# A change to a kernel

A Trainium2 kernel in Tile. Each change is traced through the code before it is run; then its result is given, and at the end why.

## The inputs

From the reference program:

~~~python
D_MODEL = 1024
BATCH = 1
SEQ = 512
DEPTH = 2
GRID_W = 64
CTX_LEN = 256
N_EVEN = (DEPTH + 1) // 2
N_ODD = DEPTH // 2
N_SUB = 3
D_FF = 2816
HEAD_DIM = 64
NA_HEADS = 12
NA_WIN_ROWS = 8
NA_WIN_COLS = 16
NA_QCOL_BLOCK = 16
NA_KCOL_BLOCK = 32
NA_W = NA_HEADS * HEAD_DIM
FNET_GROUPS = 4
FNET_GROUP_DIM = 64
FNET_W = FNET_GROUPS * FNET_GROUP_DIM
IN_EVEN = 3 * NA_W + FNET_W
MIX_EVEN = NA_W + FNET_W
GQA_Q_HEADS = 8
GQA_KV_HEADS = 2
GQA_Q_W = GQA_Q_HEADS * HEAD_DIM
GQA_KV_W = GQA_KV_HEADS * HEAD_DIM
SGU_GROUPS = 4
SGU_CHUNK = 128
SGU_GROUP_DIM = 128
SGU_W = SGU_GROUPS * SGU_GROUP_DIM
IN_ODD = GQA_Q_W + 2 * GQA_KV_W + 2 * SGU_W
MIX_ODD = GQA_Q_W + SGU_W
Q_BLOCK = 128
ROPE_THETA = 10000.0
EPS = 1e-6
NEG_INF = -1e30
kernel_name = "hybrid_natten_fnet_gqa_sgu_macaron_dit"
_drawn_inputs = setup_inputs
def setup_inputs(seed: int = 0) -> dict:
    key = jax.random.key(seed)
    ks = jax.random.split(key, 20)
    D = D_MODEL
    def nrm(k, shape, scale):
        return jax.random.normal(k, shape, jnp.float32) * scale
    return {
        "x": nrm(ks[0], (BATCH, SEQ, D), 1.0),
        "c": nrm(ks[1], (BATCH, D), 1.0),
        "ctx": nrm(ks[2], (BATCH, CTX_LEN, D), 1.0),
        "c_ctx": nrm(ks[3], (D,), 1.0),
        "norm_g": 1.0 + nrm(ks[4], (DEPTH, N_SUB, D), 0.02),
        "w_mod": nrm(ks[5], (DEPTH, D, N_SUB * 3 * D), 0.5 * D ** -0.5),
        "b_mod": nrm(ks[6], (DEPTH, N_SUB * 3 * D), 0.02),
        "ffn_w_gu": nrm(ks[7], (DEPTH, 2, D, 2 * D_FF), D ** -0.5),
        "ffn_w_down": nrm(ks[8], (DEPTH, 2, D_FF, D), D_FF ** -0.5),
        "w_in_ab": nrm(ks[9], (N_EVEN, D, IN_EVEN), D ** -0.5),
        "w_out_ab": nrm(ks[10], (N_EVEN, MIX_EVEN, D), MIX_EVEN ** -0.5),
        "qk_g_a": 1.0 + nrm(ks[11], (N_EVEN, 2, HEAD_DIM), 0.02),
        "rpb_a": nrm(ks[12], (N_EVEN, NA_HEADS, 2 * NA_WIN_ROWS - 1, 2 * NA_WIN_COLS - 1), 0.05),
        "w_in_cd": nrm(ks[13], (N_ODD, D, IN_ODD), D ** -0.5),
        "w_out_cd": nrm(ks[14], (N_ODD, MIX_ODD, D), MIX_ODD ** -0.5),
        "qk_g_d": 1.0 + nrm(ks[15], (N_ODD, 2, HEAD_DIM), 0.02),
        "v_g_c": 1.0 + nrm(ks[16], (N_ODD, SGU_W), 0.02),
        "w_s_c": nrm(ks[17], (N_ODD, SGU_GROUPS, SGU_CHUNK, SGU_CHUNK), SGU_CHUNK ** -0.5),
        "b_s_c": 1.0 + nrm(ks[18], (N_ODD, SGU_GROUPS, SGU_CHUNK), 0.02),
    }
def setup_inputs(seed=0):
    import zlib
    import numpy as np
    out = dict(_drawn_inputs(seed))
    spreads = {}
    factors = {'ctx': 2.768,
     'norm_g': 6.658,
     'qk_g_a': 8.0,
     'rpb_a': 26.195,
     'qk_g_d': 23.169,
     'v_g_c': 37.985,
     'b_s_c': 40.829}
    for name, (base, spread) in spreads.items():
        noise = np.random.default_rng([zlib.crc32(name.encode()), seed]).standard_normal(out[name].shape)
        drawn = base * np.exp(spread * noise) if base else spread * noise
        out[name] = __import__('jax').numpy.asarray(drawn.astype(out[name].dtype))
    for name, factor in factors.items():
        out[name] = (out[name] * factor).astype(out[name].dtype)
    return out
~~~

## The kernel

This version passes the check below. Parts that the changes do not touch are left out, as marked.

~~~python
import math
from itertools import count, cycle
from contextlib import ExitStack, contextmanager, nullcontext
import concourse.bass as bass
import concourse.tile as tile
from concourse import mybir
from concourse._compat import with_exitstack
from concourse.masks import make_identity
F32 = mybir.dt.float32
F32R = mybir.dt.float32r
I32 = mybir.dt.int32
BF16 = mybir.dt.bfloat16
AF = mybir.ActivationFunctionType
ALU = mybir.AluOpType
AX = mybir.AxisListType
PSUM = bass.MemoryType.PSUM
DRAM = bass.MemoryType.DRAM
P = 128
D = 1024
KT = D // P
S = 512
CTX = 256
T = S + CTX
NTT = T // P
CHUNKS = ((4, 3, 3, 3, 3, 2, 2, 2), (3, 3, 3, 3, 3, 3, 2, 2))
NACT = 3
NSLOT = 6
NWM = 2
W0, W1 = 3, 1
L0, L1 = 1, 3
TAIL = 2
LC = (0, 1)
SHE = 1.1
NRI = 8
PV = 2
EV = 3
SHO = 0.45
NDIRECT = (5, 3, 3, 3)
HD = 64
EPS = 1e-6
NA = 768
KEY0 = (0, 64, 192, 256)
LAT = (0, S)
CT = (S, CTX)
LA, LB = (0, 256), (256, 256)
@with_exitstack
def hybrid_backbone_kernel(ctx: ExitStack, tc: tile.TileContext, A: dict, out: bass.AP):
    nc = tc.nc
    V, ACT, PE, POOL = nc.vector, nc.scalar, nc.tensor, nc.gpsimd
    const = ctx.enter_context(tc.tile_pool(name="const", bufs=1))
    big = ctx.enter_context(tc.tile_pool(name="big", bufs=1))
    sm = ctx.enter_context(tc.tile_pool(name="sm", bufs=2))
    wraw = ctx.enter_context(tc.tile_pool(name="wraw", bufs=2))
    dram = ctx.enter_context(tc.tile_pool(name="dram", bufs=1, space=DRAM))
    def opened(name, **kw):
        es = ExitStack()
        return es.enter_context(tc.tile_pool(name=name, bufs=1, reuse_waits="tile", **kw)), es.close
    psum = {"a": ctx.enter_context(tc.tile_pool(name="psa", bufs=1, space=PSUM)), "n": 0}
    def set_psum(name, kind):
        if psum.get("kind") != kind:
            if "close" in psum:
                psum["close"]()
            psum["kind"] = kind
            psum["b"], psum["close"] = opened(name, space=PSUM)
    def bank(part=None):
        if part is None:
            psum["n"] += 1
            part = psum["n"] % 2
        if psum["kind"] == "single" and part:
            return psum["b"].tile([P, 512], F32, tag="pb", name="pb", bufs=4)
        return psum["a"].tile([P, 512], F32, tag="ps", name="ps", bufs=4)
    def bank2():
        return psum["b"].tile([P, 1024], F32, tag="pp", name="pp", bufs=2)
    ident = const.tile([P, P], F32, name="ident")
    make_identity(nc, ident)
    ones = const.tile([P, P], F32, name="ones")
    POOL.memset(ones, 1.0)
    ng = const.tile([P, 6, KT], F32, name="ng")
    bmod = const.tile([P, 2, 72], F32, name="bmod")
    mod = const.tile([P, 2, 2, 72], F32, name="mod")
    gsc = const.tile([P, 2, 6, KT], F32, name="gsc")
    hgt = const.tile([P, 2, 6, KT], F32, name="hgt")
    hh = big.tile([P, KT, T], F32R, tag="hh", name="hh")
    hl = big.tile([P, KT, T], F32R, tag="hl", name="hl")
    st = {"x": big.tile([P, KT, T], F32, tag="x", name="x")}
    def load_constants(pool, l, shape):
        name = ("ab", "cd")[l]
        g = pool.tile([P, 2], F32, name="gq")
        nc.sync.dma_start(g, A["gqk_" + name])
        V.tensor_scalar(g[:, 0:1], g[:, 0:1], -HD ** -0.5, None, ALU.mult)
        res = [g]
        for a, sh in (("sel_", [P] + shape), ("bsel_", [32 + shape[1], shape[0], P])):
            o = pool.tile(sh, F32R, name=a + name)
            nc.gpsimd.dma_start(o, A[a + name])
            res.append(o)
        return res
    def vec_index(col0):
        return 1 if col0 >= S else 0
    pending = []
    down_last, act_last = [], []
    def pump(n=1):
        for _ in range(n):
            if pending:
                try:
                    next(pending[0])
                except StopIteration:
                    pending.pop(0)
    def drain():
        while pending:
            pump()
    def load_silc(tiles, d0, n):
        for v, t in enumerate(tiles):
            nc.sync.dma_start(t, A["cb"][:, v, d0:d0 + n])
            ACT.activation(t, t, AF.Silu)
        return tiles
    def mod_row(w, junk, silc, vecs, outs, behind=()):
        for v in vecs:
            with issue_after(behind):
                V.tensor_tensor_reduce(junk, w, silc[v], 1.0, 0.0, ALU.mult, ALU.add, outs[v])
    def mod_finish(l, s, kind, vecs, k0=0, k1=8):
        m0 = s * 24 + kind * 8
        for v in vecs:
            md = mod[:, l, v, m0 + k0:m0 + k1]
            V.tensor_tensor(md, md, bmod[:, l, m0 + k0:m0 + k1], op=ALU.add)
            if kind == 1:
                V.scalar_tensor_tensor(gsc[:, v, l * 3 + s, k0:k1], md, 1.0, ng[:, l * 3 + s, k0:k1], ALU.add, ALU.mult)
            if kind == 2:
                V.tensor_scalar(hgt[:, v, l * 3 + s, k0:k1], md, 0.5 if s != 1 else 1.0, None, ALU.mult)
    def job_tiles(fp, kind):
        if kind == 0:
            return [fp.tile([P, 512], F32, tag="silc%d" % v, name="silc", bufs=1) for v in range(2)]
        return fp.tile([P, 512], F32, tag="wm", name="wm", bufs=NWM)
    def mod_jobs(items):
        jobs = []
        for hf in range(2):
            for n, (l, s, kind, vecs) in enumerate(items):
                for kt in range(8):
                    def job(fp, state, behind, l=l, s=s, kind=kind, vecs=vecs, kt=kt, hf=hf, n=n):
                        if n == 0 and kt == 0:
                            state["silc"] = load_silc(job_tiles(fp, 0), hf * 512, 512)
                        if kt == 0 and hf == 1:
                            state["part"] = sm.tile([P, 2, 8], F32, tag="mpart", name="mpart")
# ... lines 143 to 145 left out
                        junk = fp.tile([P, 512], BF16, tag="junk", name="junk", bufs=1)
# ... lines 147 to 155 left out
    def sqrt_table():
        d = sm.tile([P, 1], F32, tag="warm", name="warm")
        tc.keep_in_program_order(ACT.activation(d, ones[:, 0:1], AF.Sqrt))
    def rsqrt_sqrt(y, v, pool, shape, tag):
        t = pool.tile(shape, F32, tag=tag, name=tag)
        ACT.activation(y, v, AF.Sqrt)
        V.reciprocal(y, y)
        V.tensor_tensor(t, y, y, op=ALU.mult)
        V.tensor_tensor(t, t, v, op=ALU.mult)
        V.tensor_scalar(t, t, -0.5, 1.5, ALU.mult, ALU.add)
        V.tensor_tensor(y, y, t, op=ALU.mult)
    def rsqrt_newton(y, v, pool, shape, tag):
        t = pool.tile(shape, F32, tag=tag, name=tag)
        V.tensor_scalar(y.bitcast(I32), v.bitcast(I32), -0.5, float(0x5F3759DF), ALU.mult, ALU.add)
        for _ in range(3):
            V.scalar_tensor_tensor(t, y, -0.5, y, ALU.mult, ALU.mult)
            V.tensor_tensor(t, t, v, op=ALU.mult)
            V.scalar_tensor_tensor(y, t, 1.5, y, ALU.add, ALU.mult)
    class Norm:
        def __init__(self, c0, n, l, s, newton=False, room=None, tail=0):
            self.tail = tail
            self.c0, self.n, self.l, self.s, self.newton = c0, n, l, s, newton
            self.room = room or (lambda: sm.tile([P, 512], F32, tag="t2", name="t2"))
            self.acc = sm.tile([P, 512], F32, tag="nacc", name="nacc", bufs=2)
        def add(self, kt):
            xs = st["x"][:, kt, self.c0:self.c0 + self.n]
            if kt == 0:
                self.terms = [self.acc]
                ACT.activation(self.acc[:, :self.n], xs, AF.Square)
            else:
                sq = self.room()
                ACT.activation(sq[:, :self.n], xs, AF.Square)
                if kt >= KT - self.tail:
                    self.terms.append(sq)
                    return
                V.tensor_tensor(self.acc[:, :self.n], self.acc[:, :self.n], sq[:, :self.n], op=ALU.add)
        def sums(self):
# ... lines 193 to 198 left out
            ms = sm.tile([P, 4], F32, tag="ms", name="ms")
            V.tensor_scalar(ms[:, :nt], ps[:, :nt], 1.0 / D, EPS, ALU.mult, ALU.add)
            y = sm.tile([P, 4], F32, tag="ry", name="ry")
            (rsqrt_newton if self.newton else rsqrt_sqrt)(y[:, :nt], ms[:, :nt], sm, [P, nt], "rt")
            self.dg = sm.tile([P, 512], F32, tag="nacc", name="dg", bufs=2)
            V.tensor_tensor(self.dg[:, :self.n].rearrange("p (a b) -> p a b", a=nt), ident[:, None, :].broadcast_to([P, nt, P]),
                            y[:, :nt, None].broadcast_to([P, nt, P]), op=ALU.mult)
        def spread(self):
            self.rb = bank(vec_index(self.c0))
            with issue_after(down_last):
                PE.matmul(self.rb[:, :self.n], ones, self.dg[:, :self.n], start=True, stop=True)
        def tile(self, kt):
            c0, n, l, s = self.c0, self.n, self.l, self.s
            v = vec_index(c0)
            t = sm.tile([P, 512], F32, tag="t2", name="t2")
            V.scalar_tensor_tensor(t[:, :n], st["x"][:, kt, c0:c0 + n], gsc[:, v, l * 3 + s, kt:kt + 1], self.rb[:, :n], ALU.mult, ALU.mult)
            sh = mod[:, l, v, s * 24 + kt:s * 24 + kt + 1]
            hi = hh[:, kt, c0:c0 + n]
            ACT.activation(hi, t[:, :n], AF.Identity, bias=sh)
            V.scalar_tensor_tensor(hl[:, kt, c0:c0 + n], t[:, :n], sh, hi, ALU.add, ALU.subtract)
        def steps(self, w0=1, w1=2):
            for _ in range(w0):
                yield
            self.sums()
            for _ in range(w1):
                yield
            self.spread()
            for kt in range(KT):
                self.tile(kt)
    def wsplit(pool, r, bufs, tag="w", eng=V):
        n = r.shape[-1]
        h = pool.tile([P, n], F32R, tag=tag + "h", name="wh", bufs=bufs)
        lo = pool.tile([P, n], F32R, tag=tag + "l", name="wl", bufs=bufs)
        ACT.copy(h, r)
        eng.tensor_tensor(lo, r, h, op=ALU.subtract)
        return h, lo
    def wload(src, n=2048, parts=2):
        r = wraw.tile([P, 2048], F32, tag="wr", name="wr")
        nc.sync.dma_start(r[:, :n], src)
        return [r[:, i * n // parts:(i + 1) * n // parts] for i in range(parts)]
    def by_k(w, k=KT):
        h, lo = (a.rearrange("p (k c) -> p k c", k=k) for a in w)
        return [(h[:, i], lo[:, i]) for i in range(k)]
    def mm3(o, wh, wl, rh, rl, start, stop, again=False):
        PE.matmul(o, wh, rh, start=start, stop=False, skip_group_check=again)
        PE.matmul(o, wh, rl, start=False, stop=False, skip_group_check=again)
        return PE.matmul(o, wl, rh, start=False, stop=stop, skip_group_check=again)
    def issue_after(ins):
        return tc.issue_after(ins[0].ins) if ins else nullcontext()
    def mmh(o, w, kt, cs, c0, n, start, stop):
        return mm3(o, w[kt][0][:, cs], w[kt][1][:, cs], hh[:, kt, c0:c0 + n], hl[:, kt, c0:c0 + n], start, stop)
    def residual(ps_ap, dt, c0, n, l, s):
        xs = st["x"][:, dt, c0:c0 + n]
        return V.scalar_tensor_tensor(xs, ps_ap, hgt[:, vec_index(c0), l * 3 + s, dt:dt + 1], xs, ALU.mult, ALU.add)
    def fill(w, src, eng=V, behind=()):
        h, lo = w
        n = src.shape[-1]
        with issue_after(behind):
            ACT.copy(h[:, :n], src)
        eng.tensor_tensor(lo[:, :n], src, h[:, :n], op=ALU.subtract)
        return w
    LEAD = V
    def lead_ffn(fi):
        lp, close = opened("lead%d" % fi, side="right")
        wide = [[lp.tile([P, 1536], F32R, tag="%s%d" % (q, a), name="lead" + q) for q in "hl"] for a in range(4)]
        ws = [[tuple(w[:, i * 512:(i + 1) * 512] for w in wide[a]) for a in range(4)] for i in range(3)]
        def load():
            for i in range(3):
                for w, a in zip(ws[i], wload(A["wgl"][fi, i], 2048, 4)):
                    fill(w, a, LEAD, act_last)
                yield
        return ws, close, load(), lp
    def lead_mixer(src, name):
        lp, close = opened(name, side="right")
        ws = [[lp.tile([P, 1024], F32R, tag=q, name="lead" + q, bufs=3) for q in "hl"] for _ in src]
        def load():
            r = None
            for w, (a, i) in zip(ws, src):
                if i == 0:
                    r = wload(a, 1024 * (a.shape[-1] // 1024), a.shape[-1] // 1024)
                fill(w, r[i], LEAD, act_last)
                if i == 1 or len(r) == 1:
                    yield
            rest.extend(r[src[-1][1] + 1:])
        rest = []
        return [by_k(w) for w in ws], close, load(), rest
    def ffn(l, f, with_ctx, jobs=(), next_sub=None, opening=False, lead_in=None, lead_out=None):
        s = 0 if f == 0 else 2
        fi = l * 2 + f
# ... lines 288 to 291 left out
        TOP, BOT = slice(0, 4), slice(4, 8)
# ... lines 293 to 296 left out
        with tc.tile_pool(name=f"ffn{fi}", bufs=1, reuse_waits="tile") as fp:
            def slot():
                return (fp.tile([P, 512], F32R, tag="wh", name="wh", bufs=nslot), fp.tile([P, 512], F32R, tag="wl", name="wl", bufs=nslot))
            def open_t():
                pool_t[:] = opened("t%d" % fi, side="right")
            def tt(dt=F32R):
                return pool_t[0].tile([P, 4 * nh], dt, tag="tt", name="tt", bufs=8)
            def lead_slots():
                ws = [slot() for _ in range(nslot)]
                parts = []
                for _ in range(4):
                    t = tt()
                    parts += [t[:, i * 512:(i + 1) * 512] for i in range(3)]
                ws += [(parts[2 * i], parts[2 * i + 1]) for i in range(12 - nslot)]
                return [ws[4 * i:4 * i + 4] for i in range(3)]
            def sg_tile():
                return fp.tile([P, T], F32, tag="sg", name="sg", bufs=1)
            def s3_tile():
                return fp.tile([P, 512], F32, tag="s3", name="s3", bufs=1)
            def put(src):
                return fill(slot(), src)
            def k4(w):
                return [tuple(a.rearrange("p (k c) -> p k c", k=4)[:, i] for a in w) for i in range(4)]
            def lead_k(w):
                return [tuple(tuple(a[:, (kt % 2) * 256 + j * P:(kt % 2) * 256 + j * P + P] for a in w[kt // 2]) for j in range(2)) for kt in range(KT)]
            def act_tiles():
                return [fp.tile([P, T], F32R, tag="a" + q, name="a" + q, bufs=NACT) for q in "hl"]
            def finish(act, sg, q):
                act_last[:] = [ACT.copy(act[0][:, q], sg[:, q])]
                V.tensor_tensor(act[1][:, q], sg[:, q], act[0][:, q], op=ALU.subtract)
            def activate(act, c0, g, u):
                n = g.shape[-1]
                sg = sg_tile()
                ACT.activation(sg[:, :n], g, AF.Silu)
                V.tensor_tensor(sg[:, :n], sg[:, :n], u, op=ALU.mult)
                ACT.copy(act[0][:, c0:c0 + n], sg[:, :n])
                V.tensor_tensor(act[1][:, c0:c0 + n], sg[:, :n], act[0][:, c0:c0 + n], op=ALU.subtract)
            def mmg(o, w, kt, c0, n, start, stop):
                return mm3(o, w[0], w[1], hh[:, kt, c0:c0 + n], hl[:, kt, c0:c0 + n], start, stop)
            def gate_up(n):
                if n == S:
                    return [bank(), bank()]
                b = bank()
                return [b[:, :CTX], b[:, CTX:]]
            def gu(ft):
# ... lines 342 to 355 left out
                return act
            def lead(ws, each=None):
                acts = acts0
                streams = (LAT, CT) if opening else (CT, LAT) if with_ctx else (LA, LB)
# ... lines 360 to 378 left out
            def combos(i):
                if opening:
                    t = [tt() for _ in range(2)]
                else:
                    t = [pool_t[0].tile([P, 1536], F32R, tag="%s%d" % (q, i), name="tt")[:, :4 * nh] for q in "hl"]
# ... lines 384 to 387 left out
                for k in range(4):
                    o = sm.tile([P, 512], F32, tag=("nacc", "t2")[k % 2], name="tsum", bufs=2)[:, :nh]
# ... lines 390 to 394 left out
            def gu_w(ft):
# ... lines 396 to 405 left out
                s3 = put(f3)
                w12 = put(a12)
                w22 = put(a22)
                def product(o, w, bh, bl, first=True):
                    with issue_after(pe_last):
                        for k, wk in enumerate(k4(w)):
                            r = mm3(o, wk[0], wk[1], bh[:, k], bl[:, k], first and k == 0, k == 3, not first)
                    pe_last[:] = [r]
                    tick()
                def tmp(tag):
                    return sm.tile([P, 512], F32, tag=tag, name="u", bufs=2)[:, :nh]
                ox, oc, oa = (bank()[:, :nh] for _ in range(3))
                sg = sg_tile()
                def keep(tag, o):
                    t = tmp(tag)
                    ACT.copy(t, o)
                    return t
                product(ox, w11, hh[:, TOP, H1], hl[:, TOP, H1])
# ... lines 424 to 444 left out
            if opening:
                open_t()
                rows = [tt(F32) for _ in range(4)]
                ws = lead_slots()
                acts0 = [act_tiles() for _ in range(3)]
                queue = start_up(rows, ws, lead_k, fill, lead)
            else:
                acts0 = [act_tiles() for _ in range(3)]
                pool_t[:] = [lead_in[3] if len(lead_in) > 3 else lead_in[2], lead_in[1]]
                queue = lead([lead_k(w) for w in lead_in[0]])
            ndirect = NDIRECT[fi]
            ft = 3
            state = {}
            def some_jobs(n):
                for _ in range(n):
                    if jobs:
                        jobs.pop(0)(fp, state, dve_last)
            rate = len(jobs) / (7 * (20 - ndirect) + 16 * (len(CHUNKS[fi > 0]) - 1))
            due = [0.0]
            def tick():
                due[0] += rate
                while due[0] >= 1:
                    some_jobs(1)
                    due[0] -= 1
            for ci, nf in enumerate(CHUNKS[fi > 0]):
                while len(queue) < nf:
                    queue.append((gu if ft < ndirect else gu_w)(ft))
                    ft += 1
                    if opening and ft == ndirect:
                        for i in range(4):
                            combos(i)
                acts, queue = queue[:nf], queue[nf:]
                last = ci == len(CHUNKS[fi > 0]) - 1
                norms = {}
                if last:
                    some_jobs(len(jobs))
                if last and next_sub is not None:
                    sqrt_table()
                    sq = cycle([sg_tile()[:, :512], s3_tile()] + job_tiles(fp, 0) + [job_tiles(fp, 1) for _ in range(NWM)])
                    norms = {vec_index(q[0]): Norm(*q, *next_sub, room=lambda: next(sq), tail=TAIL) for q in (LAT, CT)}
                    pool_t[1]()
                    lead_next = lead_out()
                def down(dt, w, c0, n):
                    po = bank()
                    for i in range(nf):
                        cs = slice(i * P, i * P + P)
                        with issue_after(pe_last if i == 0 else ()):
                            down_last[:] = [mm3(po[:, :n], w[0][:, cs], w[1][:, cs], acts[i][0][:, c0:c0 + n], acts[i][1][:, c0:c0 + n], i == 0, i == nf - 1)]
                    dve_last[:] = [residual(po[:, :n], dt, c0, n, l, s)]
                    pump()
                    tick()
                    if norms:
                        nm = norms[vec_index(c0)]
                        nm.add(dt)
                        if dt == KT - 1:
                            pending.append(nm.steps(L0, L1) if c0 == 0 else nm.steps(W0, W1))
                    elif last:
                        nc.sync.dma_start(out[:, dt], st["x"][:, dt, :S])
                ws = []
                order = [(b, q) for b in range(KT) for q in (LAT, CT)]
                if last:
                    order = [(b, q) for q in (CT, LAT) for b in range(KT)]
                for b, q in order:
                    if q is CT and not with_ctx:
                        continue
                    if b == len(ws):
                        for r in wload(A["wdn%d_%d" % (min(fi, 1), ci)][max(fi - 1, 0), b // 4], 512 * nf, 4 if nf > 2 else 2):
                            w = put(r)
                            ws += [w] if nf > 2 else [[a[:, i * 256:(i + 1) * 256] for a in w] for i in range(2)]
                    down(b, ws[b], *q)
                    if norms and q is CT and b >= 4:
                        next(lead_next[2], None)
            if not norms:
                pool_t[1]()
                return None
# ... lines 520 to 522 left out
    def start_up(tiles, slots, lead_k, fill, lead):
# ... lines 524 to 528 left out
        nc.sync.dma_start(bmod, A["bmod"])
        nl = Norm(*LAT, 0, 0, True)
        nctx = Norm(*CT, 0, 0, True)
        def row(kind, kt, w):
            m = kind * 8 + kt
            nc.sync.dma_start(w, A["wmod"][0, m])
            mod_row(w, junk, silc, LC, [mod[:, 0, v, m:m + 1] for v in LC])
        def two_rows(i):
            if i % 3 == 2:
                return [t[:, :D] for t in tiles[:2]]
            r = wraw.tile([P, 2048], F32, tag="wr", name="wr")
            return [r[:, :D], r[:, D:]]
        def part(kt):
            for kind, w in zip((1, 0), two_rows(kt)):
                row(kind, kt, w)
                mod_finish(0, 0, kind, (0,), kt, kt + 1)
            ws = [next(room) for _ in range(3)]
            for i, w in enumerate(ws):
                nc.sync.dma_start(w, A["wgl"][0, i, :, kt * 256:(kt + 1) * 256])
            return ws
        parts = [part(0)]
        with tc.high_priority():
# ... lines 551 to 555 left out
        def each(kt):
            ws = parts.pop()
            if kt < KT - 1:
                parts.append(part(kt + 1))
            if kt < 4:
                for k in (2 * kt, 2 * kt + 1):
                    nc.sync.dma_start(x[:, k, S:], A["xT"][:, k, S:])
                    nctx.add(k)
            nl.tile(kt)
            for i in range(3):
                fill([a[:, (kt % 2) * 256:(kt % 2) * 256 + 256] for a in slots[i][kt // 2]], ws[i])
            if kt == 4:
                nctx.sums()
                nctx.spread()
            if kt == KT - 1:
                for k in range(KT):
# ... lines 572 to 574 left out
                    nctx.tile(k)
# ... lines 576 to 580 left out
    FULL = slice(0, P)
    def head_rms(rooms, q, sel, width, rows, first, last):
        for (c0, w), f, e in zip((LAT, CT), first, last):
            if c0 + w > width:
                continue
            o = rows[:sel.shape[-1], c0:c0 + w]
            sq, sh, sl = next(rooms)
            ACT.activation(sq[:, :w], q[:, c0:c0 + w], AF.Square)
            V.tensor_copy(sh[:, :w], sq[:, :w])
            V.tensor_tensor(sl[:, :w], sq[:, :w], sh[:, :w], op=ALU.subtract)
            yield 0
            PE.matmul(o, sel, sh[:, :w], start=f, stop=False)
            PE.matmul(o, sel, sl[:, :w], start=False, stop=e)
    def rows_inverse(ap, nrow, nrow_c, e, rows, rr):
        parts = []
        used = 0
        for c0, w, n in ((0, S, nrow), (S, CTX, nrow_c)):
            parts.append((c0, w, n, used, used + n * w // e))
            used += n * w // e
        rs = ap.tile([nrow, T], F32, tag="rows", name="rows", bufs=1)
        v = ap.tile([used, e], F32, tag="cv", name="cv", bufs=1)
        if nrow_c < nrow:
            POOL.memset(rs[:, S:], 0.0)
        for c0, w, n, p0, p1 in parts:
            V.tensor_scalar(rs[:n, c0:c0 + w], rows[:n, c0:c0 + w], 1.0 / HD, EPS, ALU.mult, ALU.add)
            nc.sync.dma_start(v[p0:p1], rs[:n, c0:c0 + w].rearrange("r (i e) -> r i e", e=e))
        y = ap.tile([used, e], F32, tag="cy", name="cy", bufs=1)
        rsqrt_newton(y, v, ap, [used, e], "ct")
        for c0, w, n, p0, p1 in parts:
# ... lines 610 to 612 left out
    def rows_tile(ap, nrow, **kw):
        rr = ap.tile([32 + nrow, T], F32R, name="rr", **kw)
        POOL.memset(rr.bitcast(F32), 0.0)
        return rr
    def transpose(o, p, n):
        for c in range(n):
            PE.transpose(out=o[:, c * P:(c + 1) * P], in_=p[:, c * P:(c + 1) * P], identity=ident)
    flip = [0]
    def evac(o, i):
        flip[0] ^= 1
        if flip[0]:
            ACT.copy(o, i)
        else:
            V.tensor_copy(o, i)
# ... lines 627 to 637 left out
        for _ in filler:
            pass
    def out_proj(att, wname, l, with_ctx, next_sub, close, fi):
# ... lines 641 to 647 left out
        ws, close_lead, load, lp = lead_ffn(fi)
        streams = (CT, LAT) if with_ctx else (LA, LB)
        lag = 3
        order = []
# ... lines 652 to 657 left out
        with tc.tile_pool(name="outp%d" % l, bufs=1, reuse_waits="tile") as op:
            blocks = []
            norms = [Norm(*q, *next_sub, room=lambda: op.tile([P, 512], F32, tag="sq", name="sq", bufs=4), tail=TAIL) for q in streams]
# ... lines 661 to 677 left out
    def mixer_even(lead_in):
        xd = dram.tile([P, KT, T], F32, name="xd")
        if True:
            att = [None] * KT
            mix = []
            def k3(dt):
                return mix[0].tile([P, T], dt, tag="k3", name="k3", bufs=15)
            ip, close_in = opened("in0")
            if True:
                gqs, sel, bsel = load_constants(ip, 0, [2, 4])
                def split(r, k=KT, eng=V):
                    return by_k(wsplit(ip, r, 3, eng=eng), k)
                def raw():
                    return ip.tile([P, T], F32, tag="qraw", name="qraw", bufs=3)
# ... lines 692 to 718 left out
                rooms = ([sm.tile([P, 512], F32, tag="nacc", name="sq", bufs=2)] + [ip.tile([P, 512], F32R, tag=q, name=q, bufs=1) for q in ("sqh", "sql")] for _ in count())
# ... lines 720 to 755 left out
                vx = big.tile([P, KT, T], F32, tag="x", name="vx")
                v = [vx[:, i] for i in range(KT)] + [ip.tile([P, NA], F32, name="v8")]
# ... lines 758 to 779 left out
                def fourier():
                    cs_h, cs_l = wsplit(ip, wload(A["dft_c"], 256, 1)[0], 1, tag="dft")
                    fw = wload(A["wf_ab"])
                    for g in range(2):
# ... lines 784 to 818 left out
                        evac(att[6 + g], pf[:, :T])
                def beside(main, side):
                    for cost in main:
                        next(side, None)
                        yield cost
                    yield from side
                def filler():
                    for t in range(2, 6):
                        yield from beside(qk_proj(t), qk_norm(t - 1))
                    yield from beside(fourier(), qk_norm(5))
                fill = filler()
                bias = ip.tile([P, 7, 256], F32, name="bias")
                POOL.memset(bias[:, 3], 0.0)
                def attention():
                    units = [(t, j) for t in range(6) for j in range(5)]
                    keep = {}
                    def keys(a, j):
                        local = ((0, 1), (6, 7), (7, 8), (2, 3))[j]
                        return local + (4, 5) if a == 0 else (4, 5) + local
# ... lines 838 to 855 left out
                    def soften(t, j, a, ps):
                        s = sm.tile([P, 512], F32, tag=("t2", "nacc")[a], name="s", bufs=2)
                        mx = ip.tile([P, 2], F32, tag="mx", name="mx", bufs=4)
                        sums = ip.tile([P, 2], F32, tag="sums", name="sums", bufs=4)
# ... lines 860 to 867 left out
                        else:
                            V.tensor_reduce(mx, ps.rearrange("p (a b) -> p a b", a=2), AX.X, ALU.min)
                            for i in range(2):
                                sl = slice(i * 256, i * 256 + 256)
                                ACT.activation(s[:, sl], ps[:, sl], AF.Exp, bias=mx[:, i:i + 1], scale=-1.0, accum_out=sums[:, i:i + 1])
                            V.reciprocal(sums, sums)
                            for i in range(2):
                                sl = slice(i * 256, i * 256 + 256)
                                V.tensor_scalar(s[:, sl], s[:, sl], sums[:, i:i + 1], None, ALU.mult)
                        keep[t, j, a] = s
                    def stage_t(u):
                        ps = bank()
                        transpose(ps, keep[u], 4)
                        pt = ip.tile([P, 4, P], F32, tag="pt", name="pt", bufs=3)
                        t, j, a = u
                        if (t * 10 + j * 2 + a) % EV == 0:
                            V.tensor_copy(pt, ps.rearrange("p (a b) -> p a b", a=4))
                        else:
                            ACT.copy(pt, ps.rearrange("p (a b) -> p a b", a=4))
                        keep[u] = pt
                    def stage_p(t, j):
                        pts = [keep.pop((t, j, a)) for a in range(2)]
                        last = []
                        vc = [slice((2 * t + a) * HD, (2 * t + a) * HD + HD) for a in range(2)]
                        if j == 0:
                            keep["po"] = bank()
                            att[t] = k3(F32)
                        if j < 4:
                            po = keep["po"]
                            for c, a in ((c, a) for c in range(4) for a in (1, 0)):
                                with issue_after(last):
                                    last[:] = [PE.matmul(po[a * HD:a * HD + HD, j * P:(j + 1) * P], v[keys(a, j)[c]][:, vc[a]], pts[a][:, c], start=j == 0 and c == 0, stop=j == 3 and c == 3)]
                            if j == 3:
                                evac(att[t][:, :S], po)
                            return
                        po = bank()
                        for i, c, a in ((i, c, a) for i in range(2) for c in range(2) for a in (1, 0)):
                            with issue_after(last):
                                last[:] = [PE.matmul(po[a * HD:a * HD + HD, i * P:(i + 1) * P], v[4 + c][:, vc[a]], pts[a][:, 2 * i + c], start=i == 0 and c == 0, stop=i == 1 and c == 1)]
                        evac(att[t][:, S:], po[:, :CTX])
                    nu = len(units)
                    for i in range(nu + 1):
                        if i < nu:
                            while units[i][0] not in qk:
                                next(fill)
                            stage_s(*units[i])
# ... lines 914 to 922 left out
            xn = big.tile([P, KT, T], F32, tag="x", name="xn")
# ... lines 924 to 926 left out
            def close():
                close_in()
                mix[1]()
            return out_proj(att, "wout_ab", 0, True, (0, 2), close, 1)
    def mixer_odd(lead_in):
        if True:
            att = [None] * KT
            mix = []
            def k2(dt):
                return mix[0].tile([P, S], dt, tag="k2", name="k2", bufs=16)
            ip, close_in = opened("in1")
            if True:
                gqs, sel, bsel = load_constants(ip, 1, [5, 10])
                rot = ip.tile([P, P], F32R, name="rot")
                nc.gpsimd.dma_start(rot, A["rot"])
                def split(r, k=KT, eng=V):
                    return by_k(wsplit(ip, r, 3, eng=eng), k)
                blocks = lead_in[0]
                qw = [None] + lead_in[3]
                raws = [ip.tile([P, T], F32, tag="raw", name="raw", bufs=2) for _ in range(2)]
                for c0, n, nb in (CT + (2,), LAT + (3,)):
                    if n == S:
                        drain()
                    b2 = bank2()
                    outs = [b2[:, :512], b2[:, 512:]] + [bank()] * (nb - 2)
                    for kt in range(KT):
                        for w, o in zip(blocks, outs):
                            down_last[:] = [mmh(o[:, :n], w, kt, FULL, c0, n, kt == 0, kt == KT - 1)]
                        pump()
                    if n == S:
                        drain()
                        lead_in[1]()
                        mix[:] = opened("mix1", side="right")
                        raws += [k2(F32) for _ in range(4)]
                    for q, o in zip(raws, outs):
                        ACT.copy(q[:, c0:c0 + n], o[:, :n])
                rows = bank2()
                rooms = ((ip.tile([P, 512], F32, tag="pt1", name="sq", bufs=4), ip.tile([P, 512], F32R, tag=q, name="sqh", bufs=1),
                          sm.tile([P, 512], F32R, tag="nacc", name="sql", bufs=2)) for q in cycle(("sqh", "sql")))
                for _ in head_rms(rooms, raws[0], sel[:, 0], T, rows, (True, True), (False, True)):
                    pass
                for _ in head_rms(rooms, raws[2], sel[:, 1], S, rows, (False, False), (False, False)):
                    pass
                for i in range(3):
                    w = split(qw[1] if i == 0 else qw[i - 1])
                    if i == 0:
                        qw = wload(A["wqkv_cd"][1])
                    o = bank()
                    for kt in range(KT):
                        mmh(o, w, kt, FULL, 0, S, kt == 0, kt == KT - 1)
                    ACT.copy(raws[3 + i], o)
                    for _ in head_rms(rooms, raws[3 + i], sel[:, 2 + i], S, rows, (False, False), (i == 2, False)):
                        pass
                val = ip.tile([P, NTT, P], F32, name="val")
                tv = bank2()
                transpose(tv, raws[1], 6)
                evac(val, tv[:, :T].rearrange("p (a b) -> p a b", a=6))
                ktile, qt = raws[0], raws[2:]
                trig = [ip.tile([P, S], F32, tag="pt1", name="trig", bufs=4) for _ in range(2)]
                for i in range(2):
                    nc.sync.dma_start(trig[i], A["trig"][:, i])
                vg = ip.tile([P, 512], F32, name="vg")
                nc.sync.dma_start(vg, A["vg"])
                bs = ip.tile([P, 4, P], F32, name="bs")
                nc.sync.dma_start(bs, A["bs"])
                wsT = ip.tile([P, 4, P], F32, name="wsT")
                nc.sync.dma_start(wsT, A["ws"])
                fin = []
                def qk_norm():
# ... lines 996 to 999 left out
                    for i, q in enumerate([ktile] + qt):
# ... lines 1001 to 1006 left out
                        th = ip.tile([P, S], F32R, tag="sqh", name="sqh", bufs=1)
                        tl = ip.tile([P, S], F32R, tag="sql", name="sql", bufs=1)
                        ACT.copy(th, q[:, :S])
                        V.tensor_tensor(tl, q[:, :S], th, op=ALU.subtract)
                        yield
# ... lines 1012 to 1014 left out
                        t2 = sm.tile([P, S], F32, tag="nacc", name="nacc", bufs=2)
# ... lines 1016 to 1018 left out
                        if i == 0:
                            qh, ql = ip.tile([P, T], F32R, name="kh"), ip.tile([P, T], F32R, name="kl")
                        else:
                            qh, ql = k2(F32R), k2(F32R)
                        ACT.copy(qh, q[:, :w])
                        V.tensor_tensor(ql, q[:, :w], qh, op=ALU.subtract)
                        fin.append((qh, ql))
                        yield
                def sgu(g, tails):
                    ru, rs = wload(A["wus_cd"][g])
                    wu = split(ru)
                    pu = bank()
# ... lines 1031 to 1034 left out
                    u = sm.tile([P, S], F32, tag="t2", name="u")
                    ACT.activation(u, pu, AF.Gelu_apprx_tanh)
                    ws = split(rs)
                    psv = bank()
                    for kt in range(KT):
                        mmh(psv, ws, kt, FULL, 0, S, kt == 0, kt == KT - 1)
                        if kt % 2:
                            yield 1.28
                    sv = sm.tile([P, S], F32, tag="t2", name="sv")
# ... lines 1044 to 1046 left out
                def sgu_tail(g, sv, u):
# ... lines 1048 to 1051 left out
                    vt = sm.tile([P, 512], F32, tag="nacc", name="vt", bufs=2).rearrange("p (a b) -> p a b", a=4)
                    ss = ip.tile([P, 4], F32, tag="ss", name="ss", bufs=2)
# ... lines 1054 to 1056 left out
                    y = ip.tile([P, 4], F32, tag="sy", name="sy", bufs=2)
                    rsqrt_newton(y, ss, ip, [P, 4], "st")
                    vn = sm.tile([P, 512], F32, tag="nacc", name="vn", bufs=2).rearrange("p (a b) -> p a b", a=4)
# ... lines 1060 to 1066 left out
                    m = sm.tile([P, 512], F32, tag="nacc", name="m", bufs=2).rearrange("p (a b) -> p a b", a=4)
# ... lines 1068 to 1071 left out
                def step(gens):
                    if gens:
                        try:
                            next(gens[0])
                        except StopIteration:
                            gens.pop(0)
                def sgu_all(gs, tails):
                    for g in gs:
                        for cost in sgu(g, tails):
                            step(tails)
                            yield cost
                def attention():
# ... lines 1084 to 1086 left out
                    def stage_s(t, j):
# ... lines 1088 to 1096 left out
                        for a, b in enumerate(bs):
                            mx = ip.tile([P, 1], F32, tag="mx", name="mx", bufs=4)
                            V.tensor_reduce(mx, b[:, :T], AX.X, ALU.min)
                            s = ip.tile([P, T], F32, tag=("s1", "raw")[a], name="s1", bufs=2)
                            sums = ip.tile([P, 1], F32, tag="sums", name="sums", bufs=4)
# ... lines 1102 to 1105 left out
                    def stage_t(u):
# ... lines 1107 to 1110 left out
                        pt = ip.tile([P, 4, P], F32, tag="pt1", name="pt1", bufs=4)
# ... lines 1112 to 1117 left out
                        if a == 1:
                            pc1 = ip.tile([P, 4, P], F32, tag="pc1", name="pc1", bufs=2)
# ... lines 1120 to 1122 left out
                    def stage_p(t, j):
                        pts = [keep.pop((t, j, a)) for a in range(2)]
                        if j == 0:
                            keep[t] = bank()
                        last = []
                        for c, a in ((c, a) for c in range(6) for a in (1, 0)):
                            with issue_after(last):
                                last[:] = [PE.matmul(keep[t][a * HD:a * HD + HD, j * P:(j + 1) * P], val[:, c, a * HD:a * HD + HD], pts[a][c], start=j == 0 and c == 0, stop=j == 3 and c == 5)]
                        if j == 3:
                            att[t] = k2(F32)
                            evac(att[t], keep.pop(t))
# ... lines 1134 to 1150 left out
                def filler():
                    yield from sgu_all((2, 3), tails)
                    while tails:
                        step(tails)
                        yield 0.5
                weave(attention(), filler(), SHO)
            def close():
                close_in()
                mix[1]()
            return out_proj(att, "wout_cd", 1, False, (1, 2), close, 3)
    def closing(w=None):
        if w:
            w[1]()
        if "close" in psum:
            psum["close"]()
    def lead_even():
        set_psum("pm0", "pairs")
        return lead_mixer([(A["wqk_ab"][0], 0), (A["wqk_ab"][0], 1), (A["wqk_ab"][1][:, :1024], 0)], "leadm0")
    def lead_odd():
        set_psum("pm1", "pairs")
        return lead_mixer([(A["wqkv_cd"][2], 0), (A["wqkv_cd"][2], 1), (A["wqkv_cd"][0], 0)], "leadm1")
# ... lines 1172 to 1176 left out
    ffn(1, 1, False, lead_in=w)
# ... lines 1178 to 1180 left out
    def c(a):
        return np.ascontiguousarray(a)
    def lat(a):
        return a.reshape(8, 8, 8, -1).transpose(1, 0, 2, 3).reshape(512, -1)
    def blocks(w, n):
        k, m = w.shape
        return c(w.reshape(k // 128, 128, m // n, n).transpose(2, 1, 0, 3).reshape(m // n, 128, -1))
    def pairs(b):
        m, p, n = b.shape
        return c(b.reshape(m // 2, 2, p, n).transpose(0, 2, 1, 3).reshape(m // 2, p, 2 * n))
# ... lines 1191 to 1204 left out
        for k, nf in enumerate(chunks):
# ... lines 1206 to 1241 left out
    cs = np.zeros((128, 256))
# ... lines 1243 to 1255 left out
    order = [h for t in range(4) for h in (t, t + 4)]
# ... lines 1257 to 1288 left out
def kernel(**inputs):
# ... lines 1290 to 1294 left out
    aps = {k[3:]: nc.dram_tensor(k, a.shape, mybir.dt.from_np(a.dtype), kind="ExternalInput").ap() for k, a in arrays.items()}
    out = nc.dram_tensor("out_x", (128, 8, 512), F32, kind="ExternalOutput").ap()
# ... lines 1297 to 1303 left out
~~~

## The check

Each version is built for the chip and then run in the instruction-level simulator with its race detector on. The run must end, and the outputs must be finite and agree with the reference within bounds. A version can fail by a data race, a semaphore race, a deadlock, NaN or inf, wrong values, a read of memory that it has not written, or a refusal by the build. The simulator fills memory that was never written with NaN and refuses most reads of bytes that still belong to an earlier tile. Tile gives a tile its slot at its first write; tiles of one tag take their slots in the order in which the code first writes them, while other ready work may be reordered; a deadlock over slots is found when the kernel is built.

## Change 1, to the kernel above

~~~diff
--- before.py
+++ after.py
@@ -22,12 +22,13 @@
 CTX = 256
 T = S + CTX
 NTT = T // P
-CHUNKS = ((4, 3, 3, 3, 3, 2, 2, 2), (3, 3, 3, 3, 3, 3, 2, 2))
+CHUNKS = ((4, 3, 3, 2, 2, 2, 3, 3), (2, 2, 3, 3, 3, 3, 3, 3))
 NACT = 3
 NSLOT = 6
 NWM = 2
 W0, W1 = 3, 1
 L0, L1 = 1, 3
+M0, M1 = 2, 3
 TAIL = 2
 LC = (0, 1)
 SHE = 1.1
@@ -497,13 +498,13 @@
                         nm = norms[vec_index(c0)]
                         nm.add(dt)
                         if dt == KT - 1:
-                            pending.append(nm.steps(L0, L1) if c0 == 0 else nm.steps(W0, W1))
+                            pending.append(nm.steps(M0, M1) if order[0][1] is LAT else nm.steps(L0, L1) if c0 == 0 else nm.steps(W0, W1))
                     elif last:
                         nc.sync.dma_start(out[:, dt], st["x"][:, dt, :S])
                 ws = []
                 order = [(b, q) for b in range(KT) for q in (LAT, CT)]
                 if last:
-                    order = [(b, q) for q in (CT, LAT) for b in range(KT)]
+                    order = [(b, q) for q in ((LAT, CT) if fi == 2 else (CT, LAT)) for b in range(KT)]
                 for b, q in order:
                     if q is CT and not with_ctx:
                         continue
@@ -512,7 +513,7 @@
                             w = put(r)
                             ws += [w] if nf > 2 else [[a[:, i * 256:(i + 1) * 256] for a in w] for i in range(2)]
                     down(b, ws[b], *q)
-                    if norms and q is CT and b >= 4:
+                    if norms and q is order[0][1] and b >= 4:
                         next(lead_next[2], None)
             if not norms:
                 pool_t[1]()
@@ -944,22 +945,23 @@
                 blocks = lead_in[0]
                 qw = [None] + lead_in[3]
                 raws = [ip.tile([P, T], F32, tag="raw", name="raw", bufs=2) for _ in range(2)]
-                for c0, n, nb in (CT + (2,), LAT + (3,)):
-                    if n == S:
-                        drain()
+                for c0, n, nb in (LAT + (3,), CT + (2,)):
+                    while len(pending) > (n == S):
+                        pump()
                     b2 = bank2()
                     outs = [b2[:, :512], b2[:, 512:]] + [bank()] * (nb - 2)
                     for kt in range(KT):
                         for w, o in zip(blocks, outs):
                             down_last[:] = [mmh(o[:, :n], w, kt, FULL, c0, n, kt == 0, kt == KT - 1)]
                         pump()
-                    if n == S:
-                        drain()
-                        lead_in[1]()
-                        mix[:] = opened("mix1", side="right")
-                        raws += [k2(F32) for _ in range(4)]
                     for q, o in zip(raws, outs):
                         ACT.copy(q[:, c0:c0 + n], o[:, :n])
+                    query = outs[2] if n == S else query
+                drain()
+                lead_in[1]()
+                mix[:] = opened("mix1", side="right")
+                raws += [k2(F32) for _ in range(4)]
+                ACT.copy(raws[2], query)
                 rows = bank2()
                 rooms = ((ip.tile([P, 512], F32, tag="pt1", name="sq", bufs=4), ip.tile([P, 512], F32R, tag=q, name="sqh", bufs=1),
                           sm.tile([P, 512], F32R, tag="nacc", name="sql", bufs=2)) for q in cycle(("sqh", "sql")))
~~~

### Trace

1. The hunks.
- `CHUNKS`: both tuples are reordered, and the last chunk goes from `nf` 2 to 3. Touches tags `wh`/`wl` (`bufs=nslot`), `ah`/`al` (`bufs=NACT`), `wr`, and the `wdn` arrays.
- `M0, M1 = 2, 3`: yield counts for `Norm.steps`.
- `pending.append`: picks M0, M1 when the order begins with LAT.
- `order`: the last chunk of `fi == 2` runs LAT then CT.
- The lead loading is tied to the first stream of `order`.
- `mixer_odd`: LAT comes first, with a new pump loop. The third bank (tag `ps`, 4 slots) is held as `query`. `mix1` opens after both streams and `raws[2]` is copied late.

2. Do the chunk totals hold? The old sums are 4+3+3+3+3+2+2+2 = 22 and 3·6+2+2 = 22. The new ones are 4+3+3+2+2+2+3+3 = 22 and 2+2+3·6 = 22, which is 2816/128. Both tuples keep length 8, so `rate` is unchanged. The layout loop `for k, nf in enumerate(chunks)` has its body left out. For `fi > 0`, chunk 0 takes 2 of the 3 lead acts. Chunk 1 has one left and allocates one more `ah`, so 2 are live. Later chunks hold 3, equal to NACT.

3. How many weight slots does a last chunk take?
- With `nf` = 2: `wload(..., 1024, 2)` returns 2 parts, so there are 2 `put` calls. Each adds two 256-column views to `ws`, giving 4 entries per load. Two loads (b = 0 and b = 4) use 4 slots of `wh` and 4 of `wl`.
- With `nf` = 3: `wload(..., 1536, 4)` returns 4 parts of 384 columns, and `ws += [w]` makes one slot per `b`. Two loads use 8 slots of each tag.

4. How many slots exist? `slot()` uses `bufs=nslot`. The line that sets `nslot` is left out. The printed constant is `NSLOT = 6`. `lead_slots` takes `nslot` slots plus `12 - nslot` pairs out of 12 `parts`, which needs `nslot` ≥ 6. The steps below take 6, and any value under 8 gives the same result.

5. A middle chunk with `nf` = 3: the order is (0,LAT), (0,CT), (1,LAT) and so on. The load at b = 0 fills w0..w3. The load at b = 4 comes after all readers of w0..w3 in the code. w4 and w5 take the two other slots, and w6 and w7 reuse slots whose readers were already issued. No cycle forms, which explains why `nf` = 3 worked in the middle chunks.

6. The last chunk with a context stream: `order = [(b, q) for q in (CT, LAT) for b in range(KT)]` for `fi == 0`, which has `with_ctx` and now `nf` = 3. Each `ws[b]` is read twice, once per pass. The loads happen only in the first pass, because `b == len(ws)` never holds once `len(ws)` is 8.
- (0,CT): `put` four times, and w0..w3 take 4 slots.
- (1..3,CT): these read w1..w3.
- (4,CT): `put` four times. w4 and w5 take slots 5 and 6. w6 needs a seventh slot, so one of w0..w5 must be released first.
- w0 is last read by `down(0, ws[0], LAT)` in the second pass, and w1 by `down(1, ..., LAT)`.

7. Can the second-pass matmuls run ahead and free w0? Ready work may be reordered, so each dependency is checked. The `acts` are ready. `issue_after(pe_last ...)` points at the last `product` of `gu_w`, which comes earlier. Each `down` begins with `po = bank()`, and tiles of one tag are first written in code order.
- In the last chunk `lead_out()` has run, and `lead_even` calls `set_psum("pm0", "pairs")`. With that kind, `bank()` always returns tag `ps`.
- The `po` of (6,CT) is therefore first written before the `po` of (0,LAT).
- That first write is `PE.matmul(o, wh, rh, start=...)`, which reads w6's `wh`.

8. The cycle:
- `ACT.copy(h[:, :n], src)` into w6 waits for a free `wh` slot.
- All six slots hold w0..w5, each still to be read by a LAT `down`.
- Every LAT `down` writes a `ps` tile that follows the tile of (6,CT) in tag order.
- (6,CT) waits for w6.

No slot is released on any schedule. The old last chunk held only 4 slots across both passes, within 6. If the kind were "single", the banks would alternate between `pb` and `ps`. (6,CT) and (7,CT) would then block one tag each, and they need w6 and w7, so the cycle would remain.

9. The other FFNs. `fi == 2` with (LAT, CT) also holds 8 slots across two passes, so the same cycle forms with (6,LAT) before (0,CT). `fi == 1` does so if it runs with context (its call is left out). `fi == 3` skips CT, reads each weight once and recycles its slots as in step 5.

10. Is `order[0][1]` defined when `down` reads it? `order` is assigned in the enclosing `ffn` before any `down` call. `is LAT` compares the same tuple object. For `fi == 2` the lead generator is stepped at b = 4..7 of LAT. `lead_mixer` with three sources yields after `i == 1`, then loads the third source. Four `next(..., None)` calls cover that.

11. The pump counts in `mixer_odd`.
- The LAT norm is appended after the pump at (7,LAT). With w0 = 2 and w1 = 3, pumps 1 and 2 yield, pump 3 runs `sums`, and pump 6 runs `spread` and the tiles. All this falls inside the 8 pumps of the CT pass.
- The CT norm is appended at (7,CT). Lines 520 to 522 are left out.
- `while len(pending) > (n == S)` leaves at most one entry for LAT, so `hh[:, :, :S]` is traced before its readers.
- For CT the loop drains fully before `mmh` reads `hh[:, kt, S:]`.

12. The `query` name and its bank. `query = outs[2] if n == S else query` is assigned on the first trip, which is LAT, so the name exists on the second trip. `zip(raws, outs)` stops at 2. The CT trip calls `bank()` with `* 0`, and that tile is never written. While `query` is live, the CT norm takes up to two more `ps` tiles, 3 of 4 in total. `ACT.copy(raws[2], query)` is [128, 512] PSUM to SBUF, legal for ScalarE. `mix1` opens after `lead_in[1]()`, whose readers come earlier in the code. `raws[0]` and `raws[1]` receive both column ranges. Nothing fails in this hunk.

13. Weighing. The reordering in `mixer_odd` and the pump counts close. The move to `nf` = 3 in the last chunk makes eight weight tiles live across both passes against six slots, and the tag order on `ps` stops the second pass from freeing them. This holds on every schedule and first arises in `fi == 0`. The open point is the unprinted `nslot` line. The forecast is a slot deadlock reported when the kernel is built.

Verdict before the run: it deadlocks (chance of passing: 6 in 100).

### Result

The version deadlocked.

~~~text
DeadlockException: Deadlock detected!
Tile wh_5593 (needed by I-5595, InstTensorCopy from kernel.py::258) is waiting for a slot of tag 'wh' (without tag= or offset=, a tile's tag is its name) of pool 'ffn0' (bufs=6); all of that tag's slots are held by wh_5516, wh_5520, wh_5524, wh_5528, wh_5585, wh_5589.
Tile wr_6120 (needed by I-6121, InstDMACopy from kernel.py::238) is waiting for a slot of tag 'wr' (without tag= or offset=, a tile's tag is its name) of pool 'wraw' (bufs=2); all of that tag's slots are held by wr_5583, wr_6048.
If the tiles on a line above must be live at the same time, raise bufs= for their tag or give some of them another tag.
  line 1299, in kernel: with tile.TileContext(nc, schedule_with_timeline_sim=True) as tc:
~~~

## Trying a fix

Steps 6 to 8 found it. In `ffn0`, `bufs=6` confirms step 4: wh_5516, wh_5520, wh_5524, wh_5528, wh_5585 and wh_5589 are w0 to w5, and wh_5593 is w6. Ending both `CHUNKS` tuples with 2 supplies a four-slot set, also for later two-pass FFNs, without more memory.

~~~diff
--- before.py
+++ after.py
@@ -23,5 +23,5 @@
 T = S + CTX
 NTT = T // P
-CHUNKS = ((4, 3, 3, 2, 2, 2, 3, 3), (2, 2, 3, 3, 3, 3, 3, 3))
+CHUNKS = ((4, 3, 3, 2, 2, 3, 3, 2), (2, 3, 3, 3, 3, 3, 3, 2))
 NACT = 3
 NSLOT = 6
~~~

Both tuples still sum to 22 with eight chunks. A last chunk now packs its eight blocks into four weight pairs, under six slots, so the second pass can finish. Other short chunks stay early, and the stream order and late query copy stay. The main risk is hidden: the build stopped in `ffn0`, so an early two-act chunk and the new `mixer_odd` order remain untested, and the host layout is likely generic. Slot counts there close, so passing is expected. Chance of passing: 84 in 100.

The patched version passed the check.

The pass confirms that four weight pairs in a two-pass last chunk fit six slots, and that the whole version builds and agrees with the reference; it was not run on a chip. The patch cures the fault. It gives up the three-act last chunk, moving one short chunk per tuple back to the end. The host layout, called likely generic from left-out lines, held. No hunk was tested alone, so none is proven separately.

## Why change 1 failed

The rule comes from the code: a slot of a tag is freed only after the last reader of its tile, and a tile read in both passes of the last chunk keeps its slot until the second pass. The second pass cannot run ahead: the PSUM tiles of a tag are first written in code order, so its first `po` comes after that of (6,CT), which waits for w6. Before the change these lines were protected by `nf` = 2 in the last chunk: `put` then packed two blocks `b` into each tile, so both loads together held 4 slots of `wh` and 4 of `wl`.

On a chip. The build stops while the instructions are being ordered, so no program exists and nothing reaches a chip.

The trace in hindsight. The forecast before the first run was right. Steps 3, 6, 7 and 8 decided it, and they hold. Step 4 took `nslot` = 6 from `NSLOT` because its line is left out; `bufs=6` in the message settles it. Steps 6 and 7 rested on left-out calls for `with_ctx` and `lead_out` at `fi == 0`; the deadlock in `ffn0` supports the first. Step 9's cycle for `fi == 2` is not named in the message. Steps 10 to 12 are consistent with the pass of the patched version, which leaves those lines unchanged.

To carry over. When a change moves chunk sizes so that a different size lands on a chunk whose tiles are read in two passes, count the tiles of each tag live from first write to last read and compare the count with `bufs`. Where the count is larger, look for what keeps the later pass from running ahead and freeing a slot, such as the order of first writes of another tag; with nothing of that kind there is no cycle.
